# A change to a kernel

A Trainium2 kernel in raw Bass. Each change is traced through the code before it is run; then its result is given, and at the end why.

## The inputs

From the reference program:

~~~python
D_MODEL = 1024
BATCH = 1
SEQ = 512
DEPTH = 1
A_HEADS = 8
A_HEAD_DIM = 128
A_WIDTH = A_HEADS * A_HEAD_DIM
IDX_HEADS = 8
IDX_DIM = 64
TOPK_MAX = 256
Q_BLOCK = 64
B_HEADS = 8
B_KEY_DIM = 128
B_VAL_DIM = 128
B_QK_WIDTH = B_HEADS * B_KEY_DIM
B_V_WIDTH = B_HEADS * B_VAL_DIM
CONV_WIDTH = 4
CHUNK = 64
ROPE_THETA = 500000.0
ROPE_FRACTION = 4
EPS = 1e-6
SPLIT_SIZES = (A_WIDTH, A_WIDTH, A_WIDTH, A_WIDTH,
               IDX_HEADS * IDX_DIM, IDX_DIM, IDX_HEADS,
               B_QK_WIDTH, B_QK_WIDTH, B_V_WIDTH, B_V_WIDTH, B_HEADS, B_HEADS,
               D_MODEL, D_MODEL)
D_IN = 4 * A_WIDTH + IDX_HEADS * IDX_DIM + IDX_DIM + IDX_HEADS + 2 * B_QK_WIDTH + 2 * B_V_WIDTH + 2 * B_HEADS + 2 * D_MODEL
kernel_name = "hybrid_dsa_gdn_gated_merge_block"
_drawn_inputs = setup_inputs
def setup_inputs(seed: int = 0) -> dict:
    key = jax.random.key(seed)
    ks = jax.random.split(key, 20)
    nrm = jax.random.normal
    d = D_MODEL
    conv_ch = 2 * B_QK_WIDTH + B_V_WIDTH
    dt = jnp.exp(jax.random.uniform(ks[10], (DEPTH, B_HEADS), minval=np.log(1e-3), maxval=np.log(1e-1)))
    return {
        "x": nrm(ks[0], (BATCH, SEQ, d), jnp.float32),
        "c": nrm(ks[1], (BATCH, d), jnp.float32),
        "positions": (jnp.arange(SEQ, dtype=jnp.int32)[None, :]
                      + jax.random.randint(ks[2], (BATCH, 1), 0, 1024, dtype=jnp.int32)),
        "w_ada": nrm(ks[3], (DEPTH, d, 3 * d), jnp.float32) * (0.5 * d ** -0.5),
        "b_ada": nrm(ks[4], (DEPTH, 3 * d), jnp.float32) * 0.01,
        "pre_norm_gain": 1.0 + 0.05 * nrm(ks[5], (DEPTH, d), jnp.float32),
        "post_norm_gain": 1.0 + 0.05 * nrm(ks[6], (DEPTH, d), jnp.float32),
        "w_in": nrm(ks[7], (DEPTH, d, D_IN), jnp.float32) * d ** -0.5,
        "idx_k_ln_gain": 1.0 + 0.05 * nrm(ks[8], (DEPTH, IDX_DIM), jnp.float32),
        "idx_k_ln_bias": 0.02 * nrm(ks[9], (DEPTH, IDX_DIM), jnp.float32),
        "dn_conv_w": nrm(ks[11], (DEPTH, CONV_WIDTH, conv_ch), jnp.float32) * CONV_WIDTH ** -0.5,
        "dn_a_log": jnp.log(jax.random.uniform(ks[12], (DEPTH, B_HEADS), minval=1.0, maxval=16.0)),
        "dn_dt_bias": dt + jnp.log(-jnp.expm1(-dt)),
        "dn_norm_gain": 1.0 + 0.05 * nrm(ks[13], (DEPTH, B_VAL_DIM), jnp.float32),
        "w_a_out": nrm(ks[14], (DEPTH, A_WIDTH, d), jnp.float32) * A_WIDTH ** -0.5,
        "w_b_out": nrm(ks[15], (DEPTH, B_V_WIDTH, d), jnp.float32) * B_V_WIDTH ** -0.5,
        "w_o": nrm(ks[16], (DEPTH, d, d), jnp.float32) * d ** -0.5,
    }
def setup_inputs(seed=0):
    import zlib
    import numpy as np
    out = dict(_drawn_inputs(seed))
    spreads = {}
    factors = {'b_ada': 3.62, 'idx_k_ln_gain': 4.176, 'idx_k_ln_bias': 6.978, 'dn_norm_gain': 2.752}
    for name, (base, spread) in spreads.items():
        noise = np.random.default_rng([zlib.crc32(name.encode()), seed]).standard_normal(out[name].shape)
        drawn = base * np.exp(spread * noise) if base else spread * noise
        out[name] = __import__('jax').numpy.asarray(drawn.astype(out[name].dtype))
    for name, factor in factors.items():
        out[name] = (out[name] * factor).astype(out[name].dtype)
    return out
~~~

## The kernel

This version passes the check below. Parts that the changes do not touch are left out, as marked.

~~~python
from contextlib import ExitStack
import numpy as np
import concourse.bass as bass
from concourse import mybir
ALU = mybir.AluOpType
ACT = mybir.ActivationFunctionType
AX_X = mybir.AxisListType.X
F32 = mybir.dt.float32
F32R = mybir.dt.float32r
BF16 = mybir.dt.bfloat16
I32 = mybir.dt.int32
P = 128
D = 1024
S = 512
KT = D // P
NT = S // P
HEADS = 8
HD = 128
IDX_HEADS, IDX_DIM = 8, 64
TOPK = min(256, S // 4)
CONV = 4
# ... lines 22 to 41 left out
R_CONV, R_GAIN, R_BADA, R_C = 0, CONV * 24, CONV * 24 + 8, CONV * 24 + 24
# ... lines 43 to 47 left out
N_FIRST = 5
GROUPS = 5
# ... lines 50 to 63 left out
OUT_TURN = (Q_OUT - N_FIRST) % RING
OUT_SLOTS = ([slice(0, 2), slice(2, 4)], [slice(1, 3), slice(0, 4, 3)], [slice(2, 4), slice(0, 2)],
             [slice(0, 4, 3), slice(1, 3)])[OUT_TURN]
FIRST_BANK = (1 - (Q_OUT - 1 - N_FIRST)) % PROJ_BANKS
OUT_COLS = [P * (n ^ 1 if OUT_TURN % 2 == 1 and n // 2 % 2 == (OUT_TURN == 1) else n) for n in range(8)]
N_ROUNDS = 4 * (Q_OUT - N_FIRST)
def begins(kind, h):
    return 4 * (UNITS.index((kind, h)) - N_FIRST)
# ... lines 72 to 108 left out
    at = C_FREQ
# ... lines 110 to 118 left out
        self.sem, self.steps, self.made = sem, list(steps), 0
        assert len(set(self.steps)) == len(self.steps)
    def at(self, step, h=0):
        return self.sem, h * len(self.steps) + (self.steps.index(step) + 1)
    def inc(self, step):
        assert self.steps[self.made % len(self.steps)] == step, (step, self.steps[self.made % len(self.steps)])
        self.made += 1
        return self.sem, 1
# ... lines 127 to 129 left out
def program(nc, ctx, x, positions, first_cols, w_mod, w_gate, b_gate, post_gain, w_first, w_units, cst_in, cols_in, out):
# ... lines 131 to 144 left out
    pcol = place("pcol", [P, 2, P])
# ... lines 146 to 155 left out
    h_hi = place("h_hi", [P, KT, S], F32R)
    h_lo = place("h_lo", [P, KT, S], F32R)
# ... lines 158 to 163 left out
    L = place("L", [P, HEADS, NT, P])
# ... lines 165 to 229 left out
    x_res = place("x_res", [P, NT, D], at=where["h_hi"])
    out_sb = place("out_sb", [P, NT, D], at=where["h_lo"])
# ... lines 232 to 234 left out
    first_hi = place("first_hi", [P, KT, N_FIRST, P], F32R, at=where["L"])
    first_lo = place("first_lo", [P, KT, N_FIRST, P], F32R, at=where["L"] + KT * N_FIRST * P * 4)
    mod_rows = place("mod_rows", [P, GROUPS, KT, 2 * P], at=where["diag"])
    first_raw = place("first_raw", [P, FIRST_RAW, N_FIRST, P], at=where["diag"] + GROUPS * KT * 2 * P * 4)
# ... lines 239 to 251 left out
    ps = ctx.enter_context(nc.psum_tensor("ps", [P, 8, S], F32))
    def bank(b):
        return ps[:, b, :]
# ... lines 255 to 265 left out
    G, GC, GL, BETA, EGC, EKD, EGL, NBEGC, HBETA, TMP, NBETA, NGC = range(12)
# ... lines 267 to 274 left out
    L_BANK = [6, 7, 3, 4]
    GRAM_BANK = [5, 6, 7, 4, 5, 5, 5, 5]
# ... lines 277 to 280 left out
    def pcol_at(n, h):
        return pcol[:, 0, n + h:n + h + 1]
# ... lines 283 to 290 left out
    def steps(name, names):
        return Steps(sem(name), names)
    s_rows, s_ident, s_cst, s_cols, s_pos, s_bc, s_xres, s_out = (sem(n) for n in (
        "rows_loaded", "identity_loaded", "constants_loaded", "columns_loaded", "positions_loaded", "gate_rows_loaded",
        "residual_loaded", "output_stored"))
    s_x = [sem(f"x_loaded{i}") for i in range(NT)]
    s_mod = [[sem(f"w_ada_loaded{g}_{n}") for n in range(2)] for g in range(GROUPS)]
    s_first = [sem(f"first_weights_loaded{n}") for n in range(FIRST_RAW)]
    s_raw = [sem(f"weights_loaded{s}") for s in range(RING)]
    s_gct, s_zero = sem("decay_rows_stored"), sem("inverse_tiles_zeroed")
    s_low = [sem(f"key_decay_loaded{h}") for h in range(HEADS)]
    s_pb = sem("query_decay_loaded")
    s_turned, s_kodd = sem("index_rows_gathered"), sem("odd_key_rows_loaded")
    s_back = [sem(f"index_rows_returned{n}") for n in range(4)]
    s_lst = [sem(f"lower_stored{h}") for h in range(HEADS)]
    s_blk = [sem("lower_blocks_loaded0"), sem("lower_blocks_loaded1")]
    s_inv = [sem("inverse_stored0"), sem("inverse_stored1")]
    s_pair = [sem("pairs_loaded0"), sem("pairs_loaded1")]
    s_corner = [sem("corners_stored0"), sem("corners_stored1")]
# ... lines 310 to 322 stand in the diff
    small_act = steps("small_act", ["smT", "tanh", "ab", "na", "ln", "gcT", "egc", "egl", "ekd", "kE", "kO"])
    small_dve = steps("small_dve", ["sm", "mu", "mus", "cent", "csq", "var", "iw", "z", "az", "kd0", "kd1", "beta", "sp1", "sp", "g",
                                    "gc", "ngc", "dkd", "nbeta", "hbeta", "nbegc", "kx", "ksh", "kss", "kcc", "kE"])
    small_pool = steps("small_pool", ["ms", "rstd"])
    iq_act = steps("iq_act", ["q"])
    iq_dve = steps("iq_dve", ["sh", "ss", "ad"])
    iq_pool = steps("iq_pool", ["cc"])
    LOGITS = [(2 * n + b, qt) for n in range(IDX_HEADS // 2) for qt in (1, 2, 3) for b in range(2)]
    logit_pe = steps("logit_pe", [f"l{hd}_{qt}" for hd, qt in LOGITS])
    logit_act = steps("logit_act", [f"r{hd}_{qt}" for hd, qt in LOGITS])
    logit_dve = steps("logit_dve", [f"s{hd}_{qt}" for hd, qt in LOGITS]
                      + [f"{a}{qt}" for qt in (1, 2, 3) for a in ("tril", "fill")] + ["m0"])
    top_dve = steps("top_dve", [f"{a}{t}" for t in (0, 1, 2) for a in ("max", "take")])
    ga_act = steps("ga_act", ["t"])
    key_act = steps("key_act", ["tap", "tanh"])
# ... lines 338 to 354 left out
    solve_pe = steps("solve_pe", ["kT", "Z32", "dU32", "qk", "ssq", "Z64", "T32", "vT", "dU64"])
    solve_act = steps("solve_act", ["kd", "ssq", "T32", "vb"])
# ... lines 357 to 367 left out
    attend_act = steps("attend_act", ["Vt", "e0", "e1", "e2", "e3", "pc0", "pc1", "pc2", "pc3", "hi"])
# ... lines 369 to 377 left out
    norm_dve = steps("norm_dve", [f"{a}{t}" for a in "AB" for t in range(NT)]
                     + [f"{a}{t}" for t in range(NT) for a in ("C", "x0", "x1")])
# ... lines 380 to 388 left out
    def bank_of(q):
        if PROJ_BANKS <= q < N_FIRST:
            return q
        return ((q - N_FIRST if q >= N_FIRST else q) + FIRST_BANK) % PROJ_BANKS
    def before_in_bank(q):
        return q - PROJ_BANKS if q >= N_FIRST + PROJ_BANKS else q - N_FIRST
    def slot_of(q):
        return (q - N_FIRST) % RING
    def unit_bank(kind, h):
        return bank_of(UNITS.index((kind, h)))
# ... lines 399 to 402 left out
    def _(sp):
        sp.dma_start(pos_i[:], positions).then_inc(s_pos, 16)
        sp.dma_start(cols[:], cols_in).then_inc(s_cols, 16)
        for i in range(NT):
# ... lines 407 to 409 left out
            elif i == 1:
                sp.dma_start(pcol[:], first_cols).then_inc(s_rows, 16)
        def conditioning(k):
            if k >= GROUPS:
                sp.wait_ge(*pro_pe.at(f"mod{k - GROUPS}"))
            for n in range(2):
                half = slice(n * KT // 2, (n + 1) * KT // 2)
                sp.dma_start(mod_rows[:, k % GROUPS, half, :], w_mod[k, :, half, :]).then_inc(s_mod[k % GROUPS][n], 16)
# ... lines 418 to 424 left out
        def load(q):
            if q >= N_FIRST + RING:
                sp.wait_ge(lo_made, q - N_FIRST - RING + 1)
            sp.dma_start(raw[:, slot_of(q), :, :], w_units[q - N_FIRST]).then_inc(s_raw[slot_of(q)], 16)
# ... lines 429 to 456 left out
        def pair_part(ap, h, row, col, rows, n):
            return bass.AP(ap.tensor, ap.offset + h * NT * TILE + row * P + col, [[2 * STEP, 64], [P, rows], [1, n]])
# ... lines 459 to 513 left out
        for q in range(N_FIRST, N_FIRST + RING):
            load(q)
            if q == N_FIRST:
                sp.dma_start(cst[:, 1:, :], cst_in[:, 1:, :]).then_inc(s_cst, 16)
        for r in range(-5, N_ROUNDS + 8):
            if (r - 3) % 4 == 0 and N_FIRST + RING <= (r - 3) // 4 + N_FIRST + 6 < len(UNITS):
                load((r - 3) // 4 + N_FIRST + 6)
# ... lines 521 to 555 left out
            if r in (2, 10, 38, 42):
                clear(((2, 10, 38, 42).index(r),))
            for k in range(KT):
                if r == R_MIX[1] + 6 * k:
                    gate_weights(k)
            if r == R_MIX[1] + 6 * KT + 4:
                gate_rows()
            if r == R_MIX[7] + 6:
                unit_ready(sp, "GB", KT - 1)
                sp.dma_start(x_res[:], x.rearrange("(i p) d -> p i d", p=P)).then_inc(s_xres, 16)
        for t in range(NT):
            for n in range(2):
                sp.wait_ge(*norm_dve.at(f"x{n}{t}"))
                sp.dma_start(out[blk(t), n * S:(n + 1) * S], out_sb[:, t, n * S:(n + 1) * S]).then_inc(s_out, 16)
        sp.wait_ge(s_out, 16 * 2 * NT)
# ... lines 571 to 587 stand in the diff
                if k == 0:
                    pe.wait_ge(hi_made, q - N_FIRST + 1)
                    pe.wait_ge(lo_made, q - N_FIRST + 1)
                pe.matmul(out_ap, w_hi[:, slot, k, :], rhs_hi(k), start=(k == 0), stop=False)
                pe.matmul(out_ap, w_hi[:, slot, k, :], rhs_lo(k), start=False, stop=False)
                mm = pe.matmul(out_ap, w_lo[:, slot, k, :], rhs_hi(k), start=False, stop=(k == KT - 1))
                if k == KT - 1:
                    mm.then_inc(unit_done, 1)
        def h_rhs(k):
            return h_hi[:, k, :]
        def hl_rhs(k):
            return h_lo[:, k, :]
        def part(r):
            q, quarter = r // 4 + N_FIRST, r % 4
            kind = UNITS[q][0]
# ... lines 603 to 616 left out
        pe.wait_ge(s_ident, 16)
        pe.wait_ge(*pro_dve.at("rowsI"))
        for n in range(2):
            for i in range(NT):
                pe.transpose(ps[0:2 * N_AFREQ, 2 * n, blk(i)], rexp[:, n, i, 0:2 * N_AFREQ], ident)
                mm = pe.transpose(ps[:, 2 * n + 1, blk(i)], rexp[:, n, i, 2 * N_AFREQ:], ident)
        mm.then_inc(*pro_pe.inc("tables"))
        def turn(k):
            if k == 0:
                pe.wait_ge(*pro_dve.at(f"xn{NT - 1}"))
            if k >= 2:
                pe.wait_ge(*pro_act.at(f"h{k - 2}"))
            for i in range(NT):
                mm = pe.transpose(ps[:, 6 + k % 2, blk(i)], x_sb[:, i, blk(k)], ident)
            mm.then_inc(*pro_pe.inc(f"x{k}"))
# ... lines 632 to 637 stand in the diff
                               start=True, stop=True)
            mm.then_inc(*pro_pe.inc(f"mod{k}"))
# ... lines 640 to 652 stand in the diff
                for i in range(NT):
                    mm = pe.transpose(ps[:, 6, i * P:i * P + N_SMALL], smT[0:N_SMALL, blk(i)], ident[0:N_SMALL, 0:N_SMALL])
                mm.then_inc(*small_pe.inc("smT"))
            elif r == R_DECAY:
                pe.wait_ge(s_cst, 16)
                pe.wait_ge(*small_dve.at("g"))
                g_all = gsc[:, G, :, :].rearrange("p i h -> p (i h)")
                pe.matmul(ps[:, 6, 0:NT * HEADS], triu, g_all, start=True, stop=True).then_inc(*small_pe.inc("gc"))
                pe.matmul(ps[:, 6, NT * HEADS:2 * NT * HEADS], ones, g_all, start=True, stop=True).then_inc(
                    *small_pe.inc("gl"))
                for i in range(NT):
                    mm = pe.matmul(ps[0:HEADS, 7, blk(i)], gsc[:, G, i, :], triu, start=True, stop=True)
                mm.then_inc(*small_pe.inc("gcT"))
            elif r == R_IKEY - 2:
                pe.wait_ge(*small_dve.at("kd1"))
# ... lines 668 to 671 left out
        def logits(r):
            for m, (hd, qt) in enumerate(LOGITS):
# ... lines 674 to 681 left out
                if m % 2 == 0 and m >= 4:
                    pe.wait_ge(*logit_dve.at("s{}_{}".format(*LOGITS[m - 3])))
                n = (qt + 1) * P
                rows = slice(64 * (hd % 2), 64 * (hd % 2) + 64)
                pe.matmul(ps[:, L_BANK[m % 4], 0:n], iq[rows, hd // 2, blk(qt)], kpad[rows, hd % 2, 0:n], start=True,
                          stop=True).then_inc(*logit_pe.inc(f"l{hd}_{qt}"))
# ... lines 688 to 699 left out
        def solve(h, rel):
# ... lines 701 to 709 left out
            elif rel == 7:
# ... lines 711 to 715 left out
                for i in range(NT):
                    mm = pe.matmul(packed(bank(3))[:, i], L[:, h, i, :], odd_blocks(U[:, par])[:, i], start=True, stop=True)
                mm.then_inc(*solve_pe.inc("Z32"))
            elif rel == 9:
                pe.wait_ge(*solve_dve.at("Z32", h))
                pe.wait_ge(s_T, (h + 1) * 16)
                for i in range(NT):
                    mm = pe.matmul(packed(bank(3))[:, i], T[:, i, :], odd_blocks(Zs[:])[:, i], start=True, stop=True)
# ... lines 724 to 730 left out
            elif rel == 10:
# ... lines 732 to 737 left out
                mm.then_inc(*solve_pe.inc("ssq"))
# ... lines 739 to 747 left out
            elif rel == 12:
                pe.wait_ge(*v_dve.at("s", h))
                pe.wait_ge(*solve_act.at("ssq", h))
# ... lines 751 to 842 left out
        def gate_sum():
            pe.wait_ge(*gate_dve.at(f"g{KT - 1}"))
            pe.wait_ge(*attend_act.at("pc3", HEADS - 1))
            for n in range(2):
                mm = pe.matmul(bank(3 + n), ones, gate[:, n * S:(n + 1) * S], start=True, stop=True)
# ... lines 848 to 865 left out
        for g in range(4):
            pair = OUT_SLOTS[g % 2]
            pe.wait_ge(hi_made, Q_OUT - N_FIRST + 2 * g + 2)
            pe.wait_ge(lo_made, Q_OUT - N_FIRST + 2 * g + 2)
# ... lines 870 to 892 left out
    def _(act):
        def split(q):
            slot = slot_of(q)
            act.wait_ge(s_raw[slot], ((q - N_FIRST) // RING + 1) * 16)
            if q - RING >= Q_OUT + 2:
                act.wait_ge(*norm_pe.at(f"A{NT - 1}"))
            elif q >= N_FIRST + RING:
                act.wait_ge(unit_done, q - RING + 1)
            act.activation(w_hi[:, slot], raw[:, slot], ACT.Copy).then_inc(hi_made, 1)
        def first_split(k):
            act.wait_ge(s_first[k % FIRST_RAW], (k // FIRST_RAW + 1) * 16)
            act.activation(first_hi[:, k], first_raw[:, k % FIRST_RAW], ACT.Copy).then_inc(*pro_act.inc(f"wh{k}"))
        act.wait_ge(*pro_dve.at("clampc"))
        act.activation(rsc[:], rred[:], ACT.Sin).then_inc(*pro_act.inc("sin"))
        for i in range(NT):
            act.wait_ge(s_x[i], 16)
# ... lines 909 to 916 stand in the diff
            act.activation(tab_sin[0:rows, t, :], ps[0:rows, t, :], ACT.Copy,
# ... lines 918 to 923 stand in the diff
            if k >= 2:
                act.wait_ge(*pro_pool.at(f"lo{k - 2}"))
            act.activation(h_f32[:, k % 2, :], ps[:, 6 + k % 2, :], ACT.Identity, bias=small_cols[:, 8 + k:9 + k],
                           scale=small_cols[:, 24 + k:25 + k]).then_inc(*pro_act.inc(f"h{k}"))
# ... lines 928 to 933 stand in the diff
        def small(r):
            if r == 0:
                unit_ready(act, "S", 0)
                act.activation(smT[0:N_SMALL, :], ps[0:N_SMALL, bank_of(0), :], ACT.Copy).then_inc(*small_act.inc("smT"))
            elif r == 1:
                act.wait_ge(*small_dve.at("sm"))
                act.activation(gsc[:, TMP, :, :], sm[:, :, SM_BETA:SM_BETA + HEADS], ACT.Tanh, scale=0.5).then_inc(
                    *small_act.inc("tanh"))
                act.wait_ge(*small_dve.at("az"))
                act.activation(gsc[:, EGC, :, :], gsc[:, EKD, :, :], ACT.Exp, scale=-1.0).then_inc(*small_act.inc("ab"))
                act.wait_ge(s_rows, 16)
                act.activation(small_cols[:, 48:56], pcol[:, 1, R2_ALOG:R2_ALOG + HEADS], ACT.Exp).then_inc(*small_act.inc("na"))
            elif r == 3:
                act.wait_ge(*small_dve.at("sp1"))
                act.activation(gsc[:, EGC, :, :], gsc[:, EGC, :, :], ACT.Ln).then_inc(*small_act.inc("ln"))
            elif r == R_DECAY:
                act.wait_ge(*small_pe.at("gcT"))
                act.activation(gcT[:], ps[0:HEADS, 7, :], ACT.Copy).then_inc(*small_act.inc("gcT"))
# ... lines 952 to 955 left out
            elif r == R_IKEY:
                act.wait_ge(*small_dve.at("kx"))
                act.activation(kpad[0:64, 0, :], kx[0:64, :], ACT.Copy).then_inc(*small_act.inc("kE"))
                act.activation(kpad[64:P, 1, :], kx[64:P, :], ACT.Copy).then_inc(*small_act.inc("kO"))
        def index_rows(r):
            for n in range(4):
                if r == ends_at("I", n):
                    unit_ready(act, "I", n)
                    act.activation(iq[:, n, :], bank(unit_bank("I", n)), ACT.Copy).then_inc(*iq_act.inc("q"))
            for m, (hd, qt) in enumerate(LOGITS):
                if r != R_LOGIT[m]:
                    continue
                act.wait_ge(*logit_pe.at(f"l{hd}_{qt}"))
                n = (qt + 1) * P
                act.activation(ps[:, L_BANK[m % 4], 0:n], ps[:, L_BANK[m % 4], 0:n], ACT.Relu, scale=IDX_DIM ** -0.5).then_inc(
                    *logit_act.inc(f"r{hd}_{qt}"))
        def merge_gate(n):
            unit_ready(act, "GA", n)
            act.activation(th[:, n, :], bank(unit_bank("GA", n)), ACT.Tanh, scale=0.5).then_inc(*ga_act.inc("t"))
        def key(h, rel):
            if rel == 0:
                unit_ready(act, "K", h)
                act.activation(kraw[:, h, :], bank(unit_bank("K", h)), ACT.Copy, scale=pcol_at(R_CONV + 3 * 24 + 8, h)).then_inc(
                    *key_act.inc("tap"))
            elif rel == 2:
# ... lines 981 to 985 left out
                act.activation(tz[:, 1, :], kraw[:, h, :], ACT.Tanh, scale=0.5).then_inc(*key_act.inc("tanh"))
        def low_decay(h):
            act.wait_ge(s_low[h], 16)
            act.wait_ge(*small_dve.at("ngc"))
            for i in range(NT):
                ins = act.activation(L[:, h, i, :], L[:, h, i, :], ACT.Relu, bias=gcol(NGC, h, i))
            ins.then_inc(*low_act.inc("y"))
            act.wait_ge(*low_act.at("y", h))
            act.activation(L[:, h], L[:, h], ACT.Exp, scale=-1.0).then_inc(*low_act.inc("d"))
# ... lines 995 to 999 left out
        def rows(h, rel):
            if rel == 4:
# ... lines 1002 to 1007 left out
                act.activation(yq[:], bank(unit_bank("Q", h)), ACT.Copy, scale=pcol_at(R_CONV + 3 * 24, h)).then_inc(
                    *q_act.inc("tap"))
            elif rel == 6:
# ... lines 1011 to 1013 left out
                act.activation(tz[:, 0, :], yq[:], ACT.Tanh, scale=0.5).then_inc(*q_act.inc("tanh"))
            elif rel == 8:
# ... lines 1016 to 1018 left out
                act.activation(yv[:], bank(unit_bank("V", h)), ACT.Copy, scale=pcol_at(R_CONV + 3 * 24 + 16, h)).then_inc(
                    *v_act.inc("tap"))
            elif rel == 10:
                act.wait_ge(*v_dve.at("3", h))
                act.wait_ge(*q_dve.at("s", h))
                act.activation(tz[:, 0, :], yv[:], ACT.Tanh, scale=0.5).then_inc(*v_act.inc("tanh"))
            elif rel == 12:
# ... lines 1026 to 1029 left out
                act.activation(tz[:, 1, :], bank(unit_bank("Z", h)), ACT.Tanh, scale=0.5).then_inc(*z_act.inc("tanh"))
        def solve(h, rel):
            if rel == 0:
# ... lines 1033 to 1035 left out
                for i in range(NT):
                    ins = act.activation(kd[:, h % 2, i, :], ps[:, 5, blk(i)], ACT.Copy, scale=gcol(EKD, h, i))
                ins.then_inc(*solve_act.inc("kd"))
            elif rel == 10:
                act.wait_ge(*solve_pe.at("ssq", h))
                act.activation(kst[:, SSQ, h, :], ps[:, 5, 0:NT], ACT.Copy).then_inc(*solve_act.inc("ssq"))
            elif rel == 11:
                act.wait_ge(*solve_pe.at("T32", h))
                act.activation(T[:], tiles(bank(4)), ACT.Copy).then_inc(*solve_act.inc("T32"))
            elif rel == 13:
# ... lines 1046 to 1049 left out
                for i in range(NT):
                    ins = act.activation(vb[:, i, :], ps[:, 5, blk(i)], ACT.Copy, scale=kcol(VCOL, h, i))
                ins.then_inc(*solve_act.inc("vb"))
        def scan(h, rel):
            if rel in (17, 20, 23, 26):
                i = (rel - 17) // 3
                act.wait_ge(*scan_pe.at(f"O{i}", h))
                act.activation(o_tok[:, i, :], ps[:, 6, P:2 * P], ACT.Copy).then_inc(*scan_act.inc(f"o{i}"))
                if i == NT - 1:
# ... lines 1059 to 1061 left out
                    for t in range(NT):
                        ins = act.activation(junk[:, t, :], o_tok[:, t, :], ACT.Square, scale=HD ** -0.5,
                                             accum_out=fo[:, h, 0, t:t + 1])
                    ins.then_inc(*scan_act.inc("so"))
            elif rel == 28:
                act.wait_ge(*scan_pool.at("f", h))
                for t in range(NT):
                    ins = act.activation(o_tok[:, t, :], o_tok[:, t, :], ACT.Copy, scale=fo[:, h, 1, t:t + 1])
                ins.then_inc(*scan_act.inc("on"))
            elif rel == 30:
                act.wait_ge(*scan_dve.at("og", h))
                act.activation(ob_hi[:, h, :], obt[:], ACT.Copy).then_inc(*scan_act.inc("ohi"))
        def attention_rows(h, r):
            if r == ends_at("AQ", h):
# ... lines 1076 to 1083 left out
                act.activation(qk2[h % 2][:, 0, :], bank(unit_bank("AQ", h)), ACT.Copy).then_inc(*aq_act.inc("c"))
            if r == ends_at("AK", h):
                unit_ready(act, "AK", h)
                act.activation(qk2[h % 2][:, 1, :], bank(unit_bank("AK", h)), ACT.Copy).then_inc(*ak_act.inc("c"))
            if r == ends_at("AV", h):
# ... lines 1089 to 1093 left out
                act.activation(vT[:], bank(unit_bank("AV", h)), ACT.Copy).then_inc(*av_act.inc("c"))
            if r == ends_at("AZ", h):
# ... lines 1096 to 1100 left out
                act.activation(za[:], bank(unit_bank("AZ", h)), ACT.Tanh, scale=0.5).then_inc(*az_act.inc("c"))
        SB = (3, 4, 6, 7)
        def attend(h, rel):
            if rel == 0:
# ... lines 1105 to 1107 left out
                act.activation(Vt[:].rearrange("p i f -> p (i f)"), bank(5), ACT.Copy).then_inc(*attend_act.inc("Vt"))
            elif rel == 3:
                act.wait_ge(*attend_dve.at("nb", h))
                for qt in range(NT):
                    act.activation(prob[:, keys(qt)], prob[:, keys(qt)], ACT.Exp, bias=amx[:, 1, qt:qt + 1],
                                   scale=HD ** -0.5, accum_out=amx[:, 2, qt:qt + 1]).then_inc(*attend_act.inc(f"e{qt}"))
            elif rel in (6, 7):
                for kt in (0, 1) if rel == 6 else (2, 3):
# ... lines 1116 to 1118 left out
                    act.activation(probT[:, PO[kt]:PO[kt] + S - kt * P], ps[:, SB[kt], kt * P:S], ACT.Copy).then_inc(
                        *attend_act.inc(f"pc{kt}"))
            elif rel == 9:
# ... lines 1122 to 1124 left out
                act.activation(oa_hi[h][:], oat[:], ACT.Copy).then_inc(*attend_act.inc("hi"))
        def mix(m, r):
            if r == ends_at("GB", m):
# ... lines 1128 to 1132 left out
                act.activation(th_b[:], bank(unit_bank("GB", m)), ACT.Tanh, scale=0.5).then_inc(*mix_act.inc("tb"))
            if r == ends_at("AO", m):
# ... lines 1135 to 1137 left out
                act.activation(y_hi[m][:], ysum[0][:], ACT.Copy, scale=0.5).then_inc(*mix_act.inc("yhi"))
        def inverse(b, rel):
            if rel == -4:
# ... lines 1141 to 1143 left out
                act.activation(binv[:, 1], cols[:, C_EYE:C_EYE + SUB * SUB].rearrange("p (i j) -> p i j", i=SUB), ACT.Copy).then_inc(
                    *inv_act.inc("T"))
            elif rel == len(INV_ROWS[b]):
                act.wait_ge(*inv_dve.at(f"r{SUB - 1}", b))
                act.activation(binv[:, 2], binv[:, 1].rearrange("p i j -> p j i"), ACT.Copy).then_inc(*inv_act.inc("U"))
        def corners(b):
# ... lines 1150 to 1152 left out
            act.activation(pair_xt[:], pair_x[:].rearrange("p i c -> p c i"), ACT.Copy).then_inc(*inv_act.inc("X"))
        for r in range(N_ROUNDS):
# ... lines 1155 to 1179 left out
            if r % 4 == 1 and r // 4 + N_FIRST + 2 < len(UNITS):
                split(r // 4 + N_FIRST + 2)
# ... lines 1182 to 1184 left out
        for n, part in enumerate("ABC"):
            for t in range(NT):
                act.wait_ge(*norm_pe.at(f"{part}{t}"))
                at = oscr[:, t, :, :].rearrange("p a b -> p (a b)")[:, O_COLS[part]]
                act.activation(at, o_row(t)[:, O_COLS[part]], ACT.Square, scale=1.0 / 32.0,
                               accum_out=small_cols[:, 4 * n + t:4 * n + t + 1]).then_inc(*norm_act.inc(f"{part}{t}"))
    @block.gpsimd
    def _(pool):
        def split(q):
            slot = slot_of(q)
            pool.wait_ge(hi_made, q - N_FIRST + 1)
            if q - RING >= Q_OUT + 2:
                pool.wait_ge(*norm_pe.at(f"A{NT - 1}"))
            elif q >= N_FIRST + RING:
                pool.wait_ge(unit_done, q - RING + 1)
            for ks in (slice(0, KT // 2), slice(KT // 2, KT)):
                ins = pool.tensor_tensor(w_lo[:, slot, ks], raw[:, slot, ks], w_hi[:, slot, ks].bitcast(F32), ALU.subtract)
            ins.then_inc(lo_made, 1)
# ... lines 1203 to 1205 left out
        for i in range(NT):
            pool.wait_ge(*pro_act.at(f"ssq{i}"))
# ... lines 1208 to 1212 left out
        def first_split(k):
            pool.wait_ge(*pro_act.at(f"wh{k}"))
            pool.tensor_tensor(first_lo[:, k], first_raw[:, k % FIRST_RAW], first_hi[:, k].bitcast(F32), ALU.subtract).then_inc(
# ... lines 1216 to 1218 left out
        for k in range(KT):
            pool.wait_ge(*pro_act.at(f"hi{k}"))
            pool.tensor_tensor(h_lo[:, k, :], h_f32[:, k % 2, :], h_hi[:, k, :].bitcast(F32), ALU.subtract).then_inc(
# ... lines 1222 to 1224 left out
            if k >= 6:
                split(N_FIRST + k - 6)
        pool.wait_ge(*pro_pe.at(f"mod{KT - 1}"))
# ... lines 1228 to 1252 left out
        def query(h, rel):
            if rel == 8:
                pool.wait_ge(*q_dve.at("s", h))
                if h >= 1:
                    pool.wait_ge(*solve_pe.at("ssq", h - 1))
# ... lines 1258 to 1262 left out
            elif rel == 11:
                pool.wait_ge(*solve_act.at("ssq", h))
# ... lines 1265 to 1277 left out
        for r in range(N_ROUNDS):
# ... lines 1279 to 1291 left out
            if r % 4 == 1 and r // 4 + N_FIRST + 2 < len(UNITS):
                split(r // 4 + N_FIRST + 2)
        for q in range(Q_OUT + 2, Q_OUT + 8):
            split(q)
        for t in range(NT):
            acc = small_cols[:, 16 + t:17 + t]
            pool.wait_ge(*norm_act.at(f"B{t}"))
            pool.tensor_tensor(acc, small_cols[:, t:t + 1], small_cols[:, 4 + t:5 + t], ALU.add).then_inc(
                *norm_pool.inc(f"AB{t}"))
            pool.wait_ge(*norm_pool.at(f"AB{t}"))
            pool.tensor_scalar(acc, acc, EPS, None, ALU.add).then_inc(*norm_pool.inc(f"eps{t}"))
        for t in range(NT):
            acc = small_cols[:, 16 + t:17 + t]
            pool.wait_ge(*norm_act.at(f"C{t}"))
            pool.wait_ge(*norm_pool.at(f"eps{t}"))
            pool.tensor_tensor(acc, acc, small_cols[:, 8 + t:9 + t], ALU.add).then_inc(*norm_pool.inc(f"ms{t}"))
            pool.wait_ge(*norm_pool.at(f"ms{t}"))
            pool.tensor_tensor(acc, acc, nhalf[:, 0:1], ALU.pow).then_inc(*norm_pool.inc(f"rs{t}"))
    @block.vector
    def _(dve):
        dve.wait_ge(s_pos, 16)
        dve.tensor_copy(pos_f[:], pos_i[:]).then_inc(*pro_dve.inc("posf"))
        dve.wait_ge(*pro_dve.at("posf"))
        dve.wait_ge(s_cols, 16)
        r, rc = rred[:, 0], rred[:, 1]
        dve.tensor_tensor(rang[:], pos_f[:].unsqueeze(2).to_broadcast([P, NT, N_FREQ]),
                          cols[:, C_FREQ:C_FREQ + N_FREQ].unsqueeze(1).to_broadcast([P, NT, N_FREQ]), ALU.mult).then_inc(
            *pro_dve.inc("ang"))
        dve.wait_ge(*pro_dve.at("ang"))
        magic = 1.5 * 2.0 ** 23
        dve.tensor_scalar(rturn[:], rang[:], 1.0 / (2 * np.pi), magic, ALU.mult, ALU.add).then_inc(*pro_dve.inc("turns"))
        dve.wait_ge(*pro_dve.at("turns"))
        dve.tensor_scalar(rturn[:], rturn[:], magic, None, ALU.subtract).then_inc(*pro_dve.inc("whole"))
# ... lines 1325 to 1327 left out
        dve.wait_ge(*pro_dve.at("whole"))
        dve.scalar_tensor_tensor(out=r, in0=rturn[:], scalar=-c1, in1=rang[:], op0=ALU.mult, op1=ALU.add).then_inc(
            *pro_dve.inc("r1"))
        for n, cc in ((2, c2), (3, c3)):
            dve.wait_ge(*pro_dve.at(f"r{n - 1}"))
            dve.scalar_tensor_tensor(out=r, in0=rturn[:], scalar=-cc, in1=r, op0=ALU.mult, op1=ALU.add).then_inc(
                *pro_dve.inc(f"r{n}"))
        dve.wait_ge(*pro_dve.at("r3"))
        dve.tensor_scalar(rc, r, np.pi / 2, None, ALU.add).then_inc(*pro_dve.inc("rc"))
        dve.wait_ge(*pro_dve.at("rc"))
        dve.tensor_scalar(rturn[:], rc, np.pi, -2 * np.pi, ALU.is_gt, ALU.mult).then_inc(*pro_dve.inc("wrap"))
        dve.wait_ge(*pro_dve.at("wrap"))
        dve.tensor_tensor(rc, rc, rturn[:], ALU.add).then_inc(*pro_dve.inc("rc2"))
        pi = float(np.nextafter(np.float32(np.pi), np.float32(0)))
        dve.tensor_scalar(r, r, -pi, pi, ALU.max, ALU.min).then_inc(*pro_dve.inc("clamp"))
        dve.wait_ge(*pro_dve.at("rc2"))
        dve.tensor_scalar(rc, rc, -pi, pi, ALU.max, ALU.min).then_inc(*pro_dve.inc("clampc"))
        dve.wait_ge(s_rows, 16)
        dve.tensor_scalar(small_cols[:, 16:24], pcol[:, 0, R_BADA + 8:R_BADA + 16], 1.0, None, ALU.add).then_inc(
            *pro_dve.inc("bias1"))
        dve.tensor_scalar(small_cols[:, 44:45], pcol[:, 1, R2_NG:R2_NG + 1], 0.5, None, ALU.mult).then_inc(
            *pro_dve.inc("hgain"))
        dve.wait_ge(*pro_act.at("sin"))
        made, packed_sc = rexp[:].rearrange("p a i f -> p (a i) f"), rsc[:].rearrange("p a i f -> p (a i) f")
        for name, at, count, n in (("rowsA", 0, N_AFREQ, 2), ("rowsI", N_AFREQ, N_IFREQ, P // N_IFREQ)):
            dve.tensor_copy(made[:, :, 2 * at:2 * at + n * count].rearrange("p b (m f) -> p b m f", m=n),
                            packed_sc[:, :, at:at + count].unsqueeze(2).to_broadcast([P, 2 * NT, n, count])).then_inc(
                *pro_dve.inc(name))
        def scale_rows(i):
# ... lines 1357 to 1385 stand in the diff
            if r == 1:
                dve.wait_ge(*small_pe.at("smT"))
                dve.tensor_copy(sm[:], tiles(bank(6))[:, :, 0:N_SMALL]).then_inc(*small_dve.inc("sm"))
                dve.wait_ge(*small_dve.at("sm"))
                dve.tensor_reduce(small_cols[:, 32:36], sm[:, :, 0:IDX_DIM], AX_X, ALU.add).then_inc(*small_dve.inc("mu"))
                dve.wait_ge(*small_dve.at("mu"))
                dve.tensor_scalar(small_cols[:, 32:36], small_cols[:, 32:36], 1.0 / IDX_DIM, None, ALU.mult).then_inc(
                    *small_dve.inc("mus"))
                dve.wait_ge(*small_dve.at("mus"))
                dve.tensor_tensor(cent[:], sm[:, :, 0:IDX_DIM], per_tile(small_cols[:, 32:36], IDX_DIM),
                                  ALU.subtract).then_inc(*small_dve.inc("cent"))
                dve.wait_ge(*small_dve.at("cent"))
                dve.tensor_tensor(csq[:], cent[:], cent[:], ALU.mult).then_inc(*small_dve.inc("csq"))
                dve.wait_ge(*small_dve.at("csq"))
                dve.tensor_reduce(small_cols[:, 36:40], csq[:], AX_X, ALU.add).then_inc(*small_dve.inc("var"))
                dve.tensor_scalar(sm[:, :, SM_IW:SM_IW + IDX_HEADS], sm[:, :, SM_IW:SM_IW + IDX_HEADS], IDX_HEADS ** -0.5,
                                  None, ALU.mult).then_inc(*small_dve.inc("iw"))
                dve.tensor_tensor(gsc[:, G, :, :], sm[:, :, SM_DECAY:SM_DECAY + HEADS],
                                  pcol[:, 1, R2_DT:R2_DT + HEADS].unsqueeze(1).to_broadcast([P, NT, HEADS]), ALU.add).then_inc(
# ... lines 1405 to 1444 left out
            elif r == R_IKEY:
                dve.wait_ge(*small_pe.at("kT"))
                dve.tensor_scalar(kx[:], bank(3), pcol[:, 1, R2_LNG:R2_LNG + 1], pcol[:, 1, R2_LNB:R2_LNB + 1], ALU.mult,
# ... lines 1448 to 1456 left out
        def index_rows(r):
# ... lines 1458 to 1466 left out
            for m, (hd, qt) in enumerate(LOGITS):
# ... lines 1468 to 1471 left out
                dve.wait_ge(*logit_act.at(f"r{hd}_{qt}"))
                if hd == 0:
                    ins = dve.tensor_scalar(score[:, keys(qt)], ps[:, L_BANK[m % 4], 0:n], w, None, ALU.mult)
                else:
                    dve.wait_ge(*logit_dve.at(f"s{hd - 1}_{qt}"))
                    ins = dve.scalar_tensor_tensor(out=score[:, keys(qt)], in0=ps[:, L_BANK[m % 4], 0:n], scalar=w,
                                                   in1=score[:, keys(qt)], op0=ALU.mult, op1=ALU.add)
                ins.then_inc(*logit_dve.inc(f"s{hd}_{qt}"))
# ... lines 1480 to 1507 left out
        def key(h, rel):
            if h < 7 and rel == 0:
                taps(key_dve, key_act, kraw[:, h, :], bank(unit_bank("K", h)), 1, h)
            elif h == 7 and rel in (0, 1):
                taps(key_dve, key_act, kraw[:, h, :], bank(unit_bank("K", h)), 1, h, ((1,), (2, 3))[rel])
            elif rel == 3:
                swish(key_dve, key_act, kraw[:, h, :], tz[:, 1, :], h)
        def rows(h, rel):
            if rel in (4, 5):
                taps(q_dve, q_act, yq[:], bank(unit_bank("Q", h)), 0, h, ((1,), (2, 3))[rel - 4])
            elif rel == 7:
                swish(q_dve, q_act, yq[:], tz[:, 0, :], h)
            elif rel in (8, 9):
                taps(v_dve, v_act, yv[:], bank(unit_bank("V", h)), 2, h, ((1,), (2, 3))[rel - 8])
            elif rel == 11:
                swish(v_dve, v_act, yv[:], tz[:, 0, :], h)
            elif rel == 13:
                dve.wait_ge(*z_act.at("tanh", h))
                dve.scalar_tensor_tensor(out=zb[:, h % 2, :], in0=tz[:, 1, :], scalar=1.0, in1=bank(unit_bank("Z", h)),
                                         op0=ALU.add, op1=ALU.mult).then_inc(*z_dve.inc("s"))
        def gram(h):
# ... lines 1529 to 1538 left out
            for i in range(NT):
                ins = dve.scalar_tensor_tensor(out=L[:, h, i, :], in0=ps[:, GRAM_BANK[h], blk(i)], scalar=kcol(LCOL, h, i),
                                               in1=L[:, h, i, :], op0=ALU.mult, op1=ALU.mult)
            ins.then_inc(*gram_dve.inc("L"))
# ... lines 1543 to 1573 left out
        def solve(h, rel):
            par = h % 2
            if rel == 7:
                dve.wait_ge(*solve_pe.at("Z32", h))
                mask = odd_blocks(cst[:, C_M32:C_M32 + 1, :])
                dve.tensor_tensor(odd_blocks(Zs[:]), packed(bank(3)), mask.to_broadcast([P, NT, 2, 32]), ALU.mult).then_inc(
                    *solve_dve.inc("Z32"))
            elif rel == 9:
                dve.wait_ge(*solve_pe.at("dU32", h))
                dve.tensor_tensor(odd_blocks(U[:, par]), odd_blocks(U[:, par]), packed(bank(3)), ALU.add).then_inc(
# ... lines 1584 to 1586 left out
                dve.tensor_tensor(intra[:, par], tiles(bank(4)), Dup[:], ALU.mult).then_inc(*solve_dve.inc("A"))
            elif rel == 11:
                dve.wait_ge(*solve_pe.at("Z64", h))
                dve.tensor_copy(Zs[0:64, :, 64:P], tiles(bank(3))[0:64, :, 64:P]).then_inc(*solve_dve.inc("Z64"))
            elif rel == 13:
                dve.wait_ge(*solve_pe.at("dU64", h))
                dve.wait_ge(*solve_dve.at("U32", h))
                dve.tensor_tensor(U[0:64, par, :, 64:P], U[0:64, par, :, 64:P], tiles(bank(3))[0:64, :, 64:P],
                                  ALU.add).then_inc(*solve_dve.inc("U64"))
        def scan(h, rel):
# ... lines 1597 to 1600 left out
            elif rel in (17, 20, 23):
                i = (rel - 17) // 3
                dve.wait_ge(*scan_pe.at(f"S{i}", h))
                if i == 0:
                    ins = dve.tensor_copy(state[:, 0, :], ps[:, 7, 0:P])
                else:
                    dve.wait_ge(*scan_dve.at(f"st{i - 1}", h))
                    ins = dve.scalar_tensor_tensor(out=state[:, i % 2, :], in0=state[:, (i - 1) % 2, :],
                                                   scalar=gcol(EGL, h, i), in1=ps[:, 7, 0:P], op0=ALU.mult, op1=ALU.add)
                ins.then_inc(*scan_dve.inc(f"st{i}"))
# ... lines 1611 to 1615 left out
            elif rel == 29:
# ... lines 1617 to 1619 left out
                dve.scalar_tensor_tensor(out=obt[:], in0=bank(7), scalar=small_cols[:, 44:45], in1=zb[:, h % 2, :],
# ... lines 1621 to 1625 left out
        def attention_rows(h, r):
# ... lines 1627 to 1643 left out
            if r == ends_at("AZ", h):
                dve.wait_ge(*az_act.at("c", h))
                dve.scalar_tensor_tensor(out=za[:], in0=za[:], scalar=1.0, in1=bank(unit_bank("AZ", h)), op0=ALU.add,
                                         op1=ALU.mult).then_inc(*az_dve.inc("s"))
        SB = (3, 4, 6, 7)
        def attend(h, rel):
# ... lines 1650 to 1668 left out
            elif rel == 8:
                dve.wait_ge(*attend_pe.at("pv", h))
                dve.wait_ge(*az_dve.at("s", h))
                dve.scalar_tensor_tensor(out=oat[:], in0=bank(5), scalar=0.5, in1=za[:], op0=ALU.mult,
                                         op1=ALU.mult).then_inc(*attend_dve.inc("oa"))
            elif rel == 9:
                dve.wait_ge(*attend_act.at("hi", h))
                dve.tensor_tensor(oa_lo[h][:], oat[:], oa_hi[h][:].bitcast(F32), ALU.subtract).then_inc(
                    *attend_dve.inc("lo"))
        def mix(m, r):
            if r == ends_at("BO", m):
                unit_ready(dve, "BO", m)
                dve.wait_ge(*mix_act.at("tb", m))
                dve.scalar_tensor_tensor(out=ysum[1][:], in0=th_b[:], scalar=1.0, in1=bank(unit_bank("BO", m)), op0=ALU.add,
                                         op1=ALU.mult).then_inc(*mix_dve.inc("yb"))
            if r == ends_at("AO", m):
# ... lines 1685 to 1689 left out
                dve.scalar_tensor_tensor(out=ysum[0][:], in0=th[:, m, :], scalar=1.0, in1=bank(unit_bank("AO", m)), op0=ALU.add,
# ... lines 1691 to 1696 left out
        def gate_rows(r):
            for k in range(KT):
                if r == R_MIX[1] + 6 * k + 4:
                    dve.wait_ge(s_gada[k % 2], (k // 2 + 1) * 16)
                    w = pcol[:, 0, R_C + k:R_C + k + 1]
                    if k == 0:
                        ins = dve.tensor_scalar(gate[:], ada[0][:], w, None, ALU.mult)
                    else:
                        dve.wait_ge(*gate_dve.at(f"g{k - 1}"))
                        ins = dve.scalar_tensor_tensor(out=gate[:], in0=ada[k % 2][:], scalar=w, in1=gate[:], op0=ALU.mult,
                                                       op1=ALU.add)
                    ins.then_inc(*gate_dve.inc(f"g{k}"))
            if r == R_MIX[1] + 6 * KT + 10:
                dve.wait_ge(*gate_pe.at("gate"))
                dve.wait_ge(s_bc, 32)
                for n in range(2):
                    half = slice(n * S, (n + 1) * S)
                    dve.tensor_tensor(gate[:, half], bank(3 + n), ada[0][:, half], ALU.add).then_inc(
# ... lines 1715 to 1782 left out
def laid_out(a):
# ... lines 1784 to 1788 left out
    cols[:, 0, R_C:R_C + 8] = a["c"].reshape(KT, P).T
# ... lines 1790 to 1795 left out
    mod = w_ada[:, 0:2 * D].reshape(KT, P, 2, KT, P).transpose(3, 1, 0, 2, 4).reshape(KT, P, KT, 2 * P)
    units = [unit_weights(q, a["w_in"], a["w_a_out"], a["w_b_out"], a["w_o"]) for q in range(len(UNITS))]
    first = np.stack(units[:N_FIRST]).transpose(2, 1, 0, 3)
    return {"x": a["x"], "positions": a["positions"].reshape(NT, P).T, "first_cols": cols, "w_mod": mod,
            "w_gate": w_ada[:, 2 * D:3 * D], "b_gate": b_ada[2 * D:3 * D], "post_gain": a["post_norm_gain"], "w_first": first,
            "w_units": np.stack(units[N_FIRST:])}
# ... lines 1802 to 1819 left out
~~~

## The check

Each version is built for the chip and then run in the instruction-level simulator with its race detector on. The run must end, and the outputs must be finite and agree with the reference within bounds. A version can fail by a data race, a semaphore race, a deadlock, NaN or inf, wrong values, a read of memory that it has not written, or a refusal by the build. The simulator fills memory that was never written with NaN and refuses most reads of bytes that still belong to an earlier tile.

## Change 1, to the kernel above

~~~diff
--- before.py
+++ after.py
@@ -310,13 +310,14 @@
     s_T, s_U = sem("T_loaded"), [sem("U_loaded0"), sem("U_loaded1")]
     s_gada = [sem("gate_weights_loaded0"), sem("gate_weights_loaded1")]
     hi_made, lo_made, unit_done = sem("hi_made"), sem("lo_made"), sem("unit_done")
-    pro_pe = steps("pro_pe", ["tables", "x0", "x1", "mod0", "mod1"]
-                   + [f"{a}{k}" for k in range(2, KT) for a in ("x", "mod")])
-    pro_act = steps("pro_act", ["sin"] + [f"ssq{i}" for i in range(NT)] + ["wh0", "wh1", "sinA", "sinI", "cosA", "cosI"]
-                    + [a for k in range(KT) for a in [f"h{k}", f"hi{k}"] + ([f"wh{k + 2}"] if k + 2 < KT else [])])
+    pro_pe = steps("pro_pe", ["tables", "x0", "x1", "mod0"]
+                   + [a for k in range(KT) for a in ([f"mod{k + 1}"] if k + 1 < KT else []) + ([f"x{k + 2}"] if k + 2 < KT else [])])
+    pro_act = steps("pro_act", ["sin"] + [f"ssq{i}" for i in range(NT)] + ["wh0", "wh1", "row0", "sinA", "sinI", "cosA", "cosI", "row1"]
+                    + [a for k in range(KT) for a in [f"h{k}", f"hi{k}"] + ([f"row{k + 2}", f"wh{k + 2}"] if k + 2 < KT else [])])
     pro_dve = steps("pro_dve", ["posf", "ang", "turns", "whole", "r1", "r2", "r3", "rc", "wrap", "rc2", "clamp", "clampc", "bias1", "hgain", "rowsA", "rowsI"]
-                    + [f"xn{i}" for i in range(NT)]
-                    + [f"{a}{k}" for k in range(KT) for a in [f"row{j}_" for j in range(KT)] + ["shift", "scale"]])
+                    + ["xn0", "xn1", "xn2"] + [f"row{j}_0" for j in range(1, 4)] + ["xn3"] + [f"row{j}_0" for j in range(4, KT)]
+                    + [a for k in range(KT) for a in ([f"row{j}_{k + 1}" for j in (1, 2)] if k + 1 < KT else [])
+                       + [f"shift{k}", f"scale{k}"] + ([f"row{j}_{k + 1}" for j in range(3, KT)] if k + 1 < KT else [])])
     pro_pool = steps("pro_pool", ["half", "ones"] + [f"{a}{i}" for i in range(NT) for a in ("ms", "rstd")] + ["wl0", "wl1"]
                      + [a for k in range(KT) for a in [f"lo{k}"] + ([f"wl{k + 2}"] if k + 2 < KT else [])] + ["zero"])
     small_pe = steps("small_pe", ["smT", "gc", "gl", "gcT", "kT"])
@@ -571,17 +572,22 @@
     @block.tensor
     def _(pe):
         def first_units(k):
+            last = k == KT - 1
             pe.wait_ge(*pro_act.at(f"wh{k}"))
+            pe.wait_ge(*pro_act.at(f"hi{k}"))
+            for q in range(N_FIRST):
+                pe.matmul(bank(bank_of(q)), first_hi[:, k, q, :], h_hi[:, k, :], start=(k == 0), stop=False)
+            if not last:
+                modulation(k + 1)
             pe.wait_ge(*pro_pool.at(f"wl{k}"))
-            pe.wait_ge(*pro_act.at(f"hi{k}"))
             pe.wait_ge(*pro_pool.at(f"lo{k}"))
             for q in range(N_FIRST):
-                out_ap = bank(bank_of(q))
-                pe.matmul(out_ap, first_hi[:, k, q, :], h_hi[:, k, :], start=(k == 0), stop=False)
-                pe.matmul(out_ap, first_hi[:, k, q, :], h_lo[:, k, :], start=False, stop=False)
-                mm = pe.matmul(out_ap, first_lo[:, k, q, :], h_hi[:, k, :], start=False, stop=(k == KT - 1))
-                if k == KT - 1:
+                pe.matmul(bank(bank_of(q)), first_lo[:, k, q, :], h_hi[:, k, :], start=False, stop=False)
+                mm = pe.matmul(bank(bank_of(q)), first_hi[:, k, q, :], h_lo[:, k, :], start=False, stop=last)
+                if last:
                     mm.then_inc(unit_done, 1)
+                if q == 1 and k + 2 < KT:
+                    turn(k + 2)
         def project(q, rhs_hi, rhs_lo, ks):
             slot, out_ap = slot_of(q), bank(bank_of(q))
             for k in ks:
@@ -632,6 +638,8 @@
         def modulation(k):
             if k == 0:
                 pe.wait_ge(*pro_pool.at("ones"))
+            else:
+                pe.wait_ge(*pro_dve.at(f"scale{k - 1}"))
             pe.wait_ge(*pro_dve.at(f"row{KT - 1}_{k}"))
             for n in range(2):
                 mm = pe.matmul(ps[:, 5, 2 * k + n:2 * k + n + 1], mod_rows[:, k % GROUPS, 0, n * P:(n + 1) * P], ones_p[:, 0:1],
@@ -640,13 +648,9 @@
         turn(0)
         turn(1)
         modulation(0)
-        modulation(1)
         pe.wait_ge(*pro_act.at("cosI"))
         for k in range(KT):
             first_units(k)
-            if k + 2 < KT:
-                turn(k + 2)
-                modulation(k + 2)
         def small(r):
             if r == 0:
                 pe.wait_ge(*small_act.at("smT"))
@@ -909,8 +913,14 @@
             if i > 0:
                 act.wait_ge(*pro_act.at(f"ssq{i - 1}"))
             act.activation(x_sq[:], x_sb[:, i, :], ACT.Square, accum_out=small_cols[:, i:i + 1]).then_inc(*pro_act.inc(f"ssq{i}"))
+        def first_row(k):
+            act.wait_ge(s_mod[k % GROUPS][0], (k // GROUPS + 1) * 16)
+            act.activation(mod_rows[:, k % GROUPS, 0, :], mod_rows[:, k % GROUPS, 0, :], ACT.Copy,
+                           scale=pcol[:, 0, R_C:R_C + 1]).then_inc(*pro_act.inc(f"row{k}"))
         first_split(0)
         first_split(1)
+        act.wait_ge(s_rows, 16)
+        first_row(0)
         act.wait_ge(*pro_pe.at("tables"))
         act.wait_ge(s_cols, 16)
         for t, (rows, name) in enumerate(((2 * N_AFREQ, "sinA"), (P, "sinI"))):
@@ -918,6 +928,7 @@
                            scale=cols[0:rows, C_SIGN + t:C_SIGN + t + 1]).then_inc(*pro_act.inc(name))
         for t, (rows, name) in enumerate(((2 * N_AFREQ, "cosA"), (P, "cosI"))):
             act.activation(tab_cos[0:rows, t, :], ps[0:rows, 2 + t, :], ACT.Copy).then_inc(*pro_act.inc(name))
+        first_row(1)
         for k in range(KT):
             act.wait_ge(*pro_pe.at(f"x{k}"))
             act.wait_ge(*pro_dve.at(f"scale{k}"))
@@ -928,6 +939,7 @@
             act.wait_ge(*pro_act.at(f"h{k}"))
             act.activation(h_hi[:, k, :], h_f32[:, k % 2, :], ACT.Copy).then_inc(*pro_act.inc(f"hi{k}"))
             if k + 2 < KT:
+                first_row(k + 2)
                 first_split(k + 2)
             if k >= 6:
                 split(N_FIRST + k - 6)
@@ -1357,29 +1369,35 @@
             dve.wait_ge(*pro_pool.at(f"rstd{i}"))
             dve.tensor_scalar(x_sb[:, i, :], x_sb[:, i, :], small_cols[:, 4 + i:5 + i], None, ALU.mult).then_inc(
                 *pro_dve.inc(f"xn{i}"))
-        def modulation(k):
+        def mod_sum(k, js):
             acc = mod_rows[:, k % GROUPS, 0, :]
-            for j in range(KT):
-                c_col = pcol[:, 0, R_C + j:R_C + j + 1]
-                if j % (KT // 2) == 0:
-                    dve.wait_ge(s_mod[k % GROUPS][2 * j // KT], (k // GROUPS + 1) * 16)
-                if j == 0:
-                    ins = dve.tensor_scalar(acc, acc, c_col, None, ALU.mult)
+            for j in js:
+                if j == KT // 2:
+                    dve.wait_ge(s_mod[k % GROUPS][1], (k // GROUPS + 1) * 16)
+                if j == 1:
+                    dve.wait_ge(*pro_act.at(f"row{k}"))
                 else:
                     dve.wait_ge(*pro_dve.at(f"row{j - 1}_{k}"))
-                    ins = dve.scalar_tensor_tensor(out=acc, in0=mod_rows[:, k % GROUPS, j, :], scalar=c_col, in1=acc, op0=ALU.mult,
-                                                   op1=ALU.add)
-                ins.then_inc(*pro_dve.inc(f"row{j}_{k}"))
+                dve.scalar_tensor_tensor(out=acc, in0=mod_rows[:, k % GROUPS, j, :], scalar=pcol[:, 0, R_C + j:R_C + j + 1], in1=acc,
+                                         op0=ALU.mult, op1=ALU.add).then_inc(*pro_dve.inc(f"row{j}_{k}"))
+        def mod_columns(k):
             dve.wait_ge(*pro_pe.at(f"mod{k}"))
             dve.tensor_tensor(small_cols[:, 8 + k:9 + k], ps[:, 5, 2 * k:2 * k + 1], pcol[:, 0, R_BADA + k:R_BADA + k + 1],
                               ALU.add).then_inc(*pro_dve.inc(f"shift{k}"))
             dve.scalar_tensor_tensor(out=small_cols[:, 24 + k:25 + k], in0=ps[:, 5, 2 * k + 1:2 * k + 2],
                                      scalar=small_cols[:, 16 + k:17 + k], in1=pcol[:, 0, R_GAIN + k:R_GAIN + k + 1], op0=ALU.add,
                                      op1=ALU.mult).then_inc(*pro_dve.inc(f"scale{k}"))
-        for i in range(NT):
+        for i in range(3):
             scale_rows(i)
+        mod_sum(0, range(1, 4))
+        scale_rows(3)
+        mod_sum(0, range(4, KT))
         for k in range(KT):
-            modulation(k)
+            if k + 1 < KT:
+                mod_sum(k + 1, (1, 2))
+            mod_columns(k)
+            if k + 1 < KT:
+                mod_sum(k + 1, range(3, KT))
         swap_all = [i // 16 * 16 + (i + 8) % 16 for i in range(32)]
         swap_idx = [(i + 8) % 16 if i < 16 else i for i in range(32)]
         def small(r):
~~~

### Trace

1. Hunks in order.
 - Step lists: `pro_pe` interleaves mod{k+1} and x{k+2}; `pro_act` gains row0..row7; `pro_dve` loses row0_k and interleaves xn3, the row sums and shift/scale.
 - PE `first_units`: hi×hi for all units first, then `modulation(k + 1)`, then the lo products, with `turn(k + 2)` after q == 1. Unit banks, bank 5, banks 6/7.
 - PE `modulation`: new wait on scale{k-1}; `modulation(1)` and the loop calls move into `first_units`.
 - ACT: `first_row(k)` scales mod_rows[:, k % 5, 0] in place; called for 0, 1 and k+2.
 - DVE: `modulation` is split into `mod_sum` (j from 1) and `mod_columns`, interleaved with `scale_rows`.

2. Do the step lists match the code, as `inc` asserts? PE issues tables, x0, x1, mod0, then k=0: mod1, x2; k=3: mod4, x5; k=6: mod7 only; k=7: nothing. The list gives exactly that. ACT issues wh0, wh1, row0, sinA, sinI, cosA, cosI, row1, then h0, hi0, row2, wh2, and for k=6 and 7 only h, hi. DVE issues xn0..xn2, row1_0..row3_0, xn3, row4_0..row7_0, then row1_1, row2_1, shift0, scale0, row3_1..row7_1; the last trip is shift7, scale7. All agree, and no name repeats.

3. Is row0's scaling fed? `act.wait_ge(s_rows, 16)` precedes `first_row(0)`, so pcol is loaded; R_C = 96 + 24 = 120, and its eight columns end at 127. `act.wait_ge(s_mod[k % GROUPS][0], (k // GROUPS + 1) * 16)` covers mod_rows rows 0..3 (half 0). For k=0 the value is 16, for k=5 group 0 at 32. A per-partition fp32 `scale` column on an ACTIVATE is a legal operand, and the arithmetic is the same fp32 product that DVE formed.

4. DVE no longer waits on s_mod[..][0]. Are rows 1..3 safe? For j=1, `dve.wait_ge(*pro_act.at(f"row{k}"))` follows the ACT instruction that waited for the whole half-0 transfer; j=2 and 3 chain through row{j-1}. For j=4 = KT // 2 the wait on half 1 remains. Row 4 of an earlier mod_sum call cannot be skipped: for k>0 it is in range(3, KT). Closed.

5. Can a refill overwrite a group still in use, or can the ACT in-place write hit an old reader? `conditioning(5)` waits mod0. mod0 follows row7_0, which follows every DVE read and the ACT row0 write. ACT row5 waits for the refill at 32, so it also follows mod0's reading of row 0. The same chain keeps the semaphore waits ordered: ACT's wait at 16 precedes row0, then mod0, then the second increment.

6. Bank 5: can PE write while DVE reads? `modulation(k + 1)` waits scale{k}; shift{k} is earlier on the DVE's queue. DVE reads columns 2k, 2k+1 only after mod{k}. The first reading of k=0 is after mod0, and mod1 waits scale0. The Trainium skill's PSUM page counts any two-engine access to one bank × quadrant as a collision; this wait keeps them apart, and every mod matmul is a complete group, so clearing bits loses nothing. After mod7, `first_units(7)` waits hi7, which needs h7, which waits scale7, so no DVE read of bank 5 survives into later PE work.

7. Accumulation in the unit banks: for k=0 the first matmul to each unit's bank is hi×hi with start=True; the two lo products then have start=False. Reordering by term never reopens a group. Do the five units occupy different banks from 5, 6 and 7? `bank_of` returns q for PROJ_BANKS <= q < 5 and otherwise a value below PROJ_BANKS, so they stay among the first five banks if PROJ_BANKS is at most 5; its definition is left out, and the diff leaves this mapping unchanged. At k=7 each q's last matmul has stop and increments unit_done in q order, giving 1..5 as before.

8. Operand reads: hi×hi waits wh{k} and hi{k}; first_lo and h_lo are used only after wl{k} and lo{k}. `turn(k + 2)` writes bank 6 + k % 2 after `h{k}`, the last reader of that bank. At k=5, turn(7) writes bank 7 after h5 while ACT's next read, h6, is in bank 6. h6 waits x6. These are separate.

9. Deadlock, start-up: xn3 sits behind row1_0..3_0, needing ACT row0. Row0 precedes ACT's wait on `tables`, and between ssq3 and row0 ACT waits only s_first, s_rows, s_mod. PE does tables before turn(0), which waits xn3. mod0 waits row7_0. ACT then does cosI and row1; DVE gets row1_1, row2_1, then waits mod0, scale0. ACT h0, hi0; PE hi×hi, then mod1 with scale0 and row7_1. No cycle.

10. Middle trip k=3: ACT h3 needs x3, scale3, lo1. DVE reaches scale3 after row1_4, which needs ACT row4, issued at k=2 after hi2. scale3 also needs mod3, issued in `first_units(2)` after hi2, with scale2 and row7_3. x3 comes from `first_units(1)` after lo1. All precede h3. Last: k=7, scale7 needs mod7 in `first_units(6)` after hi6; ACT's split at k=6 comes after hi6, so mod7 does not depend on it.

11. SP refill order is left out. The dependencies it meets: conditioning(k) waits mod{k-5}, which now needs hi{k-6}, and ACT issues wh{k-5} before h{k-6}. So conditioning(7) must not precede the first-weight load 2. Any interleaving of the two streams by k satisfies this; nothing printed shows otherwise.

12. `small_cols` for h{k}: shift{k} precedes scale{k} on DVE. bias1 was awaited through later pro_dve counts in the row chain. `pool.wait_ge(*pro_pe.at(f"mod{KT - 1}"))` still follows every read and write of mod_rows, now including ACT row7, through row7_7. Pool's own lo7 does not depend on that wait.

13. Weighing: no printed line yields a fault. The riskiest new access is ACT's in-place row 0 read by DVE, closed by the `row{k}` wait, and next PE on bank 5, closed by the scale{k-1} wait. The residual risk is a deadlock from the unseen SP order. The forecast is that the version passes.

Verdict before the run: it passes the check (chance of passing: 88 in 100).

### Result

The version passed the check.

## Why change 1 passed

A near version deadlocked:

~~~text
DeadlockException: Deadlock detected!
simulate(): machine quiescent with 36 timeline(s) still parked — deadlock:
  core 0 I-211: parked on SemWait { wait: SyncWait { sync_type: semaphore, id: 173, ant_name: Some("pro_pool"), wait_mode: sem_ge_imm, wait_value: Some(14), wait_reg: None }, receive_overhead_ns: 0 }
  core 0 I-5066: parked on SemWait { wait: SyncWait { sync_type: semaphore, id: 172, ant_name: Some("pro_dve"), wait_mode: sem_ge_imm, wait_value: Some(31), wait_reg: None }, receive_overhead_ns: 8 }
[cut]
~~~

From that version to this one:

~~~diff
--- before.py
+++ after.py
@@ -313,6 +313,6 @@
     pro_pe = steps("pro_pe", ["tables", "x0", "x1", "mod0"]
                    + [a for k in range(KT) for a in ([f"mod{k + 1}"] if k + 1 < KT else []) + ([f"x{k + 2}"] if k + 2 < KT else [])])
-    pro_act = steps("pro_act", ["sin"] + [f"ssq{i}" for i in range(NT)] + ["wh0", "wh1", "row0", "sinA", "sinI", "cosA", "cosI"]
-                    + [a for k in range(KT) for a in [f"h{k}", f"hi{k}"] + ([f"row{k + 1}"] if k + 1 < KT else []) + ([f"wh{k + 2}"] if k + 2 < KT else [])])
+    pro_act = steps("pro_act", ["sin"] + [f"ssq{i}" for i in range(NT)] + ["wh0", "wh1", "row0", "sinA", "sinI", "cosA", "cosI", "row1"]
+                    + [a for k in range(KT) for a in [f"h{k}", f"hi{k}"] + ([f"row{k + 2}", f"wh{k + 2}"] if k + 2 < KT else [])])
     pro_dve = steps("pro_dve", ["posf", "ang", "turns", "whole", "r1", "r2", "r3", "rc", "wrap", "rc2", "clamp", "clampc", "bias1", "hgain", "rowsA", "rowsI"]
                     + ["xn0", "xn1", "xn2"] + [f"row{j}_0" for j in range(1, 4)] + ["xn3"] + [f"row{j}_0" for j in range(4, KT)]
@@ -929,4 +929,5 @@
         for t, (rows, name) in enumerate(((2 * N_AFREQ, "cosA"), (P, "cosI"))):
             act.activation(tab_cos[0:rows, t, :], ps[0:rows, 2 + t, :], ACT.Copy).then_inc(*pro_act.inc(name))
+        first_row(1)
         for k in range(KT):
             act.wait_ge(*pro_pe.at(f"x{k}"))
@@ -938,7 +939,6 @@
             act.wait_ge(*pro_act.at(f"h{k}"))
             act.activation(h_hi[:, k, :], h_f32[:, k % 2, :], ACT.Copy).then_inc(*pro_act.inc(f"hi{k}"))
-            if k + 1 < KT:
-                first_row(k + 1)
             if k + 2 < KT:
+                first_row(k + 2)
                 first_split(k + 2)
             if k >= 6:
~~~

The fragile place is the new ACT/DVE loop. DVE issues `mod_sum(k + 1, (1, 2))` before `mod_columns(k)`, so scale{k} sits behind row1_{k+1}, which waits for ACT's row{k+1}. ACT's h{k} in turn waits for scale{k}. The code breaks the circle by issuing rows ahead: `first_row(1)` stands before the loop, and `first_row(k + 2)` follows hi{k}, so row{k+1} never waits for h{k}.

The near version issued `first_row(k + 1)` after hi{k}. There row1 came after h0, h0 waited for scale0, scale0 was queued behind row1_1, and row1_1 waited for row1: a cycle at k = 0.

The message fits. In `pro_dve`, 16 steps end at rowsI, xn0 to xn2 reach 19, row1_0 to row3_0 reach 22, xn3 is 23, row7_0 is 27, row1_1 and row2_1 are 28 and 29, shift0 is 30 and scale0 is 31. I-5066, waiting for 31, is therefore likely ACT's h0. The `pro_pool` value 14 is wl2; that waiter, I-211, is likely downstream, since wl2 needs wh2, which ACT issues after hi0. The message names neither engine.

The rule comes from the code: an engine's queue cannot reach an increment placed behind a wait that needs it.

The trace in hindsight. The forecast was right. Steps 9 and 10 decided it: step 9 puts row1 after cosI and ahead of ACT's first h0, and step 10 traces row4, issued after hi2, to scale3 and h3. That is exactly the distance which the near version got wrong. 

Step 13 ranked the in-place row 0 access and bank 5 as riskiest, though the near version shows that the row{k+1} to scale{k} order was the tighter place.

Step 7 rested on the left-out definition of PROJ_BANKS, and step 11 on the left-out SP load order. The pass settles step 11's doubt about a deadlock there, and any bank overlap that the simulator would flag; for the chip both are not run.

To carry over. When part of a chain moves to another engine and the consumer starts the next trip's work before finishing this trip's, check that the producer issues the next trip's step before its own wait on this trip's result, and test trip 0 by hand.
